# A change to a kernel

A Trainium2 kernel in raw Bass. Each change is traced through the code before it is run; then its result is given, and at the end why.

## The inputs

From the reference program:

~~~python
D_MODEL = 1024
BATCH = 1
SEQ = 256
DEPTH = 1
HEAD_DIM = 64
N_HEADS_MOBA = 8
N_HEADS_RWKV = 8
W_MOBA = N_HEADS_MOBA * HEAD_DIM
W_RWKV = N_HEADS_RWKV * HEAD_DIM
MOBA_BLOCK = 256
MOBA_TOPK = 3
Q_CHUNK = 32
NUM_BUCKETS = 32
MAX_DISTANCE = 1024
D_FF = 2816
DECAY_LORA = 64
AAA_LORA = 64
GATE_LORA = 160
RMS_EPS = 1e-6
GN_EPS = HEAD_DIM * 1e-5
IN_COLS = 3 * W_MOBA + 3 * W_RWKV + 2 * D_MODEL
kernel_name = "hybrid_moba_rwkv7_macaron"
_drawn_inputs = setup_inputs
def setup_inputs(seed: int = 0) -> dict:
    key = jax.random.key(seed)
    ks = iter(jax.random.split(key, 48))
    L, D = DEPTH, D_MODEL
    nrm = lambda shape, s: s * jax.random.normal(next(ks), shape, jnp.float32)
    uni = lambda shape, lo, hi: jax.random.uniform(next(ks), shape, jnp.float32, lo, hi)
    return {
        "x": jax.random.normal(next(ks), (BATCH, SEQ, D), jnp.float32),
        "rel_bias": nrm((NUM_BUCKETS, N_HEADS_MOBA), 0.1),
        "norm_ffn1": 1.0 + nrm((L, D), 0.05),
        "ffn1_gate": _dense(next(ks), (L, D, D_FF), D),
        "ffn1_up": _dense(next(ks), (L, D, D_FF), D),
        "ffn1_down": _dense(next(ks), (L, D_FF, D), D_FF),
        "norm_mix": 1.0 + nrm((L, D), 0.05),
        "w_in": _dense(next(ks), (L, D, IN_COLS), D),
        "mix_rkv": uni((L, 3, W_RWKV), 0.0, 1.0),
        "mix_wag": uni((L, 3, D), 0.0, 1.0),
        "w_lora_a": _dense(next(ks), (L, D, DECAY_LORA), D),
        "w_lora_b": _dense(next(ks), (L, DECAY_LORA, W_RWKV), DECAY_LORA, 0.1),
        "w0": uni((L, W_RWKV), -6.5, -1.5),
        "a_lora_a": _dense(next(ks), (L, D, AAA_LORA), D),
        "a_lora_b": _dense(next(ks), (L, AAA_LORA, W_RWKV), AAA_LORA, 0.1),
        "a0": nrm((L, W_RWKV), 0.1),
        "g_lora_a": _dense(next(ks), (L, D, GATE_LORA), D),
        "g_lora_b": _dense(next(ks), (L, GATE_LORA, W_RWKV), GATE_LORA),
        "k_k": 0.85 + nrm((L, W_RWKV), 0.05),
        "k_a": 1.0 + nrm((L, W_RWKV), 0.05),
        "r_k": nrm((L, N_HEADS_RWKV, HEAD_DIM), 0.1),
        "ln_x_w": 1.0 + nrm((L, W_RWKV), 0.05),
        "ln_x_b": nrm((L, W_RWKV), 0.02),
        "proj_a": _dense(next(ks), (L, W_MOBA, D), W_MOBA),
        "proj_b": _dense(next(ks), (L, W_RWKV, D), W_RWKV),
        "w_out": _dense(next(ks), (L, D, D), D),
        "norm_ffn2": 1.0 + nrm((L, D), 0.05),
        "ffn2_gate": _dense(next(ks), (L, D, D_FF), D),
        "ffn2_up": _dense(next(ks), (L, D, D_FF), D),
        "ffn2_down": _dense(next(ks), (L, D_FF, D), D_FF),
        "norm_final": 1.0 + nrm((D,), 0.05),
    }
def setup_inputs(seed=0):
    import zlib
    import numpy as np
    out = dict(_drawn_inputs(seed))
    spreads = {}
    factors = {'rel_bias': 6.669,
     'w_lora_a': 8.0,
     'w_lora_b': 8.0,
     'a_lora_a': 4.762,
     'a_lora_b': 4.783,
     'a0': 4.563,
     'k_k': 5.559,
     'k_a': 3.994,
     'ln_x_w': 4.118,
     'ln_x_b': 8.0,
     'norm_ffn2': 2.935}
    for name, (base, spread) in spreads.items():
        noise = np.random.default_rng([zlib.crc32(name.encode()), seed]).standard_normal(out[name].shape)
        drawn = base * np.exp(spread * noise) if base else spread * noise
        out[name] = __import__('jax').numpy.asarray(drawn.astype(out[name].dtype))
    for name, factor in factors.items():
        out[name] = (out[name] * factor).astype(out[name].dtype)
    return out
~~~

## The kernel

This version passes the check below. Parts that the changes do not touch are left out, as marked.

~~~python
from contextlib import ExitStack
import concourse.bass as bass
from concourse import mybir
import numpy as np
F32 = mybir.dt.float32
F32R = mybir.dt.float32r
ALU = mybir.AluOpType
ACT = mybir.ActivationFunctionType
P = 128
T = 256
D = 1024
KD = D // P
FF = 2816
FT = FF // P
W = 256
H = 8
HD = 64
WM = H * HD
HT = WM // P
C = 64
NCH = T // C
# ... lines 22 to 34 left out
N_GATE = N_V + WM // W
N_PROJ = N_GATE + 2 * D // W
# ... lines 37 to 41 left out
for _name, _cols in (("norm_ffn1", KD), ("norm_mix", KD), ("norm_ffn2", KD), ("norm_final", KD),
                     ("mix_wag", 3 * KD), ("mix_rkv", 3 * HT), ("w0", HT), ("a0", HT), ("k_k", HT),
# ... lines 44 to 53 stand in the diff
def shape_constants():
# ... lines 55 to 73 stand in the diff
    exact = NB // 2
    large = exact + (np.log(np.maximum(n, exact).astype(np.float32) / np.float32(exact))
                     / np.float32(np.log(MAXD / exact)) * np.float32(NB - exact)).astype(np.int32)
    bucket = np.where(n < exact, n, np.minimum(large, NB - 1))
# ... lines 78 to 89 left out
z_done a_done g_done sig_w a_ready g_ready decay_ready scan_inputs
dve_chain kk_sq_in kk_sq kk_ss kk_norm kk_inv kk_spread kk_scaled rkk_ready rkk_sum rk_wide rk_spread bonus_done
# ... lines 92 to 101 stand in the diff
def trunk(nc, A, consts, out):
    bias_dram = nc.dram_tensor("bias_rows", (H, 384), F32, kind="Internal").ap()
    with ExitStack() as ctx:
        def sb(name, shape, dt=F32, scope=ctx):
# ... lines 106 to 112 stand in the diff
        x = sb("x", [P, KD, T])
        cst = sb("cst", [P, C_ALL])
# ... lines 115 to 117 left out
        rstd = sb("rstd", [P, T + 2])
        bias_sb = sb("bias_sb", [H, 384])
# ... lines 120 to 125 stand in the diff
            return vec[:, VECS[name][0] + i:VECS[name][0] + i + 1]
        with ExitStack() as sc:
# ... lines 128 to 138 left out
        with ExitStack() as mix:
            def mb(name, shape, dt=F32, scope=mix):
                return sb(name, shape, dt, scope)
# ... lines 142 to 149 left out
            aa = mb("aa", [P, HT, T])
            AR = mb("AR", [P, 2, HT, T])
            kt = mb("kt", [P, HT, T])
# ... lines 153 to 158 left out
            dpc = one[:, :, 0:C]
# ... lines 160 to 186 left out
            with ExitStack() as sc:
# ... lines 188 to 191 left out
                stat = mb("stat", [P, H, 8], scope=sc)
            with ExitStack() as sc:
# ... lines 194 to 210 stand in the diff
                pa = mb("pa", [P, 2, 2, T], scope=sc)
                mg = mb("mg", [P, KD, T], scope=sc)
# ... lines 213 to 219 stand in the diff
                  A["ffn2_gate"][0].rearrange("(c p) f -> p c f", p=P)]
# ... lines 221 to 230 left out
        def vector_rows(engine, name, signal):
            (at, cols), src = VECS[name], A[name]
            flat = {1: "d -> d", 2: "l d -> (l d)", 3: "l a d -> (l a d)"}[len(src.shape)]
            src = (src if len(src.shape) == 1 else src.rearrange(flat)).rearrange("(c p) -> c p", p=P)
            engine.dma_start(vec_rows[at:at + cols, :], src).then_inc(signal, 16)
        block = ctx.enter_context(nc.Block())
        @block.sync
        def _(sp):
# ... lines 239 to 247 left out
            for f, base, down in FFN:
# ... lines 249 to 264 left out
                if f == 0:
# ... lines 266 to 276 left out
                    with sp.Fori(0, D // W // 2) as i:
                        for s in range(2):
                            cols = bass.ds(i * (2 * W) + s * W, W)
# ... lines 280 to 296 left out
        def _(pool):
            def squares(q, signal, first, step, pairs=4):
                for c in range(pairs):
                    pool.wait_ge(signal, first + c * step)
                    pair = x[:, 2 * c:2 * c + 2]
# ... lines 302 to 331 left out
            def mixed(which, dst, signal):
# ... lines 333 to 336 left out
                nc.gpsimd.tensor_tensor(dst, dst, h_m[:, :, 1:T + 1], ALU.add).then_inc(signal, 1)
            mixed(0, xa0, sg["xw_ready"])
            pool.wait_ge(sg["tw_done"], 1)
            mixed(2, xa0, sg["xg_ready"])
# ... lines 341 to 346 stand in the diff
        def _(act):
            def hi(n, half, slot, kts=KD):
# ... lines 349 to 351 left out
                nc.scalar.activation(whi[slot][:, 0:kts], raw[slot][:, 0:kts], ACT.Copy).then_inc(sg["hi_ready"], 1)
            def hi_at(n, kts=KD):
                hi(n, landings(n), n % 2, kts)
            def rms_root(q, cols=slice(0, T + 2)):
                act.wait_ge(sg["mean_sq"], q + 1)
                nc.scalar.activation(rstd[:, cols], bank[4][:, cols], ACT.Sqrt,
                                     bias=cst[:, C_EPS:C_EPS + 1]).then_inc(sg["rms_ready"], 1)
# ... lines 359 to 435 left out
            for c in range(6, 20):
# ... lines 437 to 455 left out
                if c in (10, 11):
                    act.wait_ge(sg["bias_flip"], c - 9)
                    for q in range(2 * (c - 10), 2 * (c - 10) + 2):
                        nc.scalar.activation(bias[:, 2 * q:2 * q + 2],
                                             bank[4 + q % 2][:].rearrange("p (h t) -> p h t", h=2),
                                             ACT.Copy).then_inc(sg["bias_ready"], 1)
                if c >= 11:
                    attend(c - 11)
            for q in range(4):
# ... lines 465 to 468 left out
                dst = AX[:, 0, :, 0:HD] if arr is None else arr[:, 0].rearrange("p (h n) -> p h n", n=HD)
                nc.scalar.activation(dst, bank[0][:].rearrange("p (h n) -> p h n", n=HD),
                                     ACT.Copy).then_inc(sg["vt_ready"], 1)
            def norm_square(J):
                ts = slice(J * P, (J + 1) * P)
                act.wait_ge(sg["gdiff"], J + 1)
                nc.scalar.activation(tmp[:, :, ts], yy[:, :, ts], ACT.Square).then_inc(sg["gsq"], 1)
            def norm_root(J):
                act.wait_ge(sg["gvar"], J + 1)
# ... lines 478 to 513 stand in the diff
                    norm_root(1)
                act.wait_ge(sg["yb_ready"], J + 1)
                nc.scalar.activation(ybhi[:, :, J * P:(J + 1) * P], kt[:, :, J * P:(J + 1) * P],
                                     ACT.Copy).then_inc(sg["yb_hi"], 1)
            def hi_half(c, half):
                if half == 0:
                    act.wait_ge(w_landed[c % 2], 16 * landings(N_PROJ + c))
                    act.wait_ge(sg["proj_a"], c - 1)
                else:
                    act.wait_ge(sg["multiplied"], N_PROJ + c - 1)
                ks_ = slice(half * HT, (half + 1) * HT)
                nc.scalar.activation(whi[c % 2][:, ks_], raw[c % 2][:, ks_],
                                     ACT.Copy).then_inc(sg["hi_ready"] if half else sg["pa_hi"], 1)
# ... lines 527 to 554 left out
        def _(dve):
            chain = [0]
            def link(ins):
                chain[0] += 1
                ins.then_inc(sg["dve_chain"], 1)
                dve.wait_ge(sg["dve_chain"], chain[0])
            def lo(n, slot, kts=KD):
                dve.wait_ge(sg["hi_ready"], n + 1)
                nc.vector.tensor_tensor(wlo[slot][:, 0:kts], raw[slot][:, 0:kts],
                                        whi[slot][:, 0:kts].bitcast(F32), ALU.subtract).then_inc(sg["lo_ready"], 1)
# ... lines 565 to 798 left out
            for q in range(4):
# ... lines 800 to 803 left out
                dve.wait_ge(sg["vt_done"], 2 * q + 2)
# ... lines 805 to 811 stand in the diff
                nc.vector.tensor_tensor(yy[:, :, ts], yy[:, :, ts],
                                        bank[NORM_BANKS[J][0]][:].rearrange("p (j t) -> p j t", j=HT),
                                        ALU.subtract).then_inc(sg["gdiff"], 1)
            def norm_scale(J):
                dve.wait_ge(sg["gstd"], J + 1)
                link(nc.vector.reciprocal(gs[:, H:2 * H], gs[:, 0:H]))
                nc.vector.tensor_copy(gx[:].rearrange("p j (a n) -> p (j a) n", a=2),
                                      gs[:, H:2 * H].unsqueeze(2).to_broadcast([P, H, HD])).then_inc(sg["gscale"], 1)
            def norm_apply(J):
                ts = slice(J * P, (J + 1) * P)
                dve.wait_ge(sg["gspread"], J + 1)
                link(nc.vector.tensor_tensor(yy[:, :, ts], yy[:, :, ts],
                                             bank[NORM_BANKS[J][0]][:].rearrange("p (j t) -> p j t", j=HT), ALU.mult))
                dve.wait_ge(sg["bonus_done"], 3)
                for j in range(HT):
                    last = nc.vector.scalar_tensor_tensor(out=yy[:, j, ts], in0=yy[:, j, ts], scalar=v("ln_x_w", j),
                                                          in1=k[:, j, ts], op0=ALU.mult, op1=ALU.add)
                link(last)
# ... lines 830 to 901 stand in the diff
                    norm_apply(1)
                dve.wait_ge(sg["yb_hi"], J + 1)
                ts = slice(J * P, (J + 1) * P)
                nc.vector.tensor_tensor(yblo[:, :, ts], kt[:, :, ts], ybhi[:, :, ts].bitcast(F32),
                                        ALU.subtract).then_inc(sg["yb_lo"], 1)
            dve.wait_ge(sg["gate_sigmoid"], 8)
            def gated_a(c):
                dve.wait_ge(sg["proj_a"], c + 1)
                link(nc.vector.tensor_tensor(pa[:, c % 2], gates[:, 2 * c:2 * c + 2], bank2(2 * (c % 2)), ALU.mult))
            def lo_half(c, half):
                if half == 0:
                    dve.wait_ge(sg["pa_hi"], c - 1)
                else:
                    dve.wait_ge(sg["hi_ready"], N_PROJ + c + 1)
# ... lines 916 to 958 left out
        def _(pe):
            mm = nc.tensor.matmul
            def part(dst, lhsT, rhs, start=False):
                return mm(dst, lhsT, rhs, start=start, stop=True, skip_group_check=True)
# ... lines 963 to 1091 left out
            for j in range(HT):
                dst = bank[4 + j // 2][:, (j % 2) * T:(j % 2 + 1) * T]
# ... lines 1094 to 1098 left out
            def attend(i):
                if i < H:
                    j, bs = i // 2, slice(64 * (i % 2), 64 * (i % 2) + 64)
# ... lines 1102 to 1118 left out
                if i >= 2:
                    h = i - 2
                    j, bs = h // 2, slice(64 * (h % 2), 64 * (h % 2) + 64)
# ... lines 1122 to 1130 left out
            for c in range(10, 12):
                pe.wait_ge(sg["lo_ready"], N_RKV + c + 1)
                pe.wait_ge(sg["mix_taken"], c - 1)
                for j in range(2):
                    ts = slice(j * P, (j + 1) * P)
                    dst = bank[c % 2][:, j * T:(j + 1) * T]
# ... lines 1137 to 1157 left out
            for q in range(4):
                if q == 1:
                    attend(9)
                for J in range(2):
                    if q:
                        pe.wait_ge((sg["vt_ready"], sg["tok_ready"])[J], q)
                    else:
                        pe.wait_ge(sg["mix_taken"], 20)
                    for j in range(HT):
                        src = (vv[:, j], AR[:, 0, j], bc[:, j], kc[:, j])[q]
# ... lines 1168 to 1174 stand in the diff
                pe.wait_ge(sg["gsq"], J + 1)
                for j in range(HT):
                    last = part(bank[NORM_BANKS[J][1]][:, 2 * j:2 * j + 2], tmp[:, j, J * P:(J + 1) * P],
                                mat("head_mean")[:, 0:P:HD], j == 0)
                last.then_inc(sg["gvar"], 1)
            def norm_spread(J):
                pe.wait_ge(sg["gscale"], J + 1)
                for j in range(HT):
# ... lines 1183 to 1293 stand in the diff
                    pe.wait_ge(sg["lo_ready"], N_PROJ + c + 1)
                if m == 0 and c >= 2:
                    pe.wait_ge(sg["pa_lo"], c - 1)
                    pe.wait_ge(sg["merged"], c - 1)
                s = c % 2
                for j in range(HT):
                    last = three(bank[2 * s][:, m * T:(m + 1) * T], s, j, slice(m * P, (m + 1) * P),
# ... lines 1301 to 1312 stand in the diff
                s = c % 2
                if c >= 2:
                    proj_a(c, 0)
                    proj_a(c, 1)
                    pe.wait_ge(sg["lo_ready"], N_PROJ + c + 1)
# ... lines 1318 to 1362 left out
~~~

## The check

Each version is built for the chip and then run in the instruction-level simulator with its race detector on. The run must end, and the outputs must be finite and agree with the reference within bounds. A version can fail by a data race, a semaphore race, a deadlock, NaN or inf, wrong values, a read of memory that it has not written, or a refusal by the build. The simulator fills memory that was never written with NaN and refuses most reads of bytes that still belong to an earlier tile.

## Change 1, to the kernel above

~~~diff
--- before.py
+++ after.py
@@ -44,10 +44,11 @@
                      ("k_a", HT), ("r_k", HT), ("ln_x_w", HT), ("ln_x_b", HT)):
     VECS[_name] = (sum(c for _, c in VECS.values()), _cols)
 NVEC = sum(c for _, c in VECS.values())
-CONSTS = ("ident", "flip", "mean_d", "head_sum", "head_mean", "low_a", "low_r", "g2", "lev2", "lev4",
-          "lev8", "lev16", "lev32")
+CONSTS = ("ident", "flip", "mean_d", "head_sum", "head_mean")
 CCOL = {name: i * P for i, name in enumerate(CONSTS)}
-C_SUI, C_EPS = len(CONSTS) * P, len(CONSTS) * P + HD
+CHUNK = ("sui", "low_a", "low_r", "g2", "lev2", "lev4", "lev8", "lev16", "lev32")
+KCOL = {name: len(CONSTS) * P + i * C for i, name in enumerate(CHUNK)}
+C_SUI, C_EPS = KCOL["sui"], len(CONSTS) * P + len(CHUNK) * C
 C_HOT = C_EPS + 2
 C_NEG = C_HOT + 384
 C_ALL = C_NEG + 384
@@ -55,19 +56,19 @@
     c = np.zeros((P, C_ALL), np.float32)
     i = np.arange(P)[:, None]
     j = np.arange(P)[None, :]
-    same = i // C == j // C
     eye = i == j
     mats = {
         "ident": eye, "flip": i + j == P - 1, "mean_d": np.full((P, P), 1.0 / D),
         "head_sum": i // HD == j // HD, "head_mean": (i // HD == j // HD) / HD,
-        "low_a": same & (i < j), "low_r": same & (i <= j),
-        "g2": eye | ((i // 2 == j // 2) & (i < j)),
     }
-    for b in (2, 4, 8, 16, 32):
-        mats[f"lev{b}"] = eye | ((i // (2 * b) == j // (2 * b)) & (i // b % 2 == 1) & (j // b % 2 == 0))
     for name, m in mats.items():
         c[:, CCOL[name]:CCOL[name] + P] = m
-    c[:, C_SUI:C_SUI + HD] = i % HD == np.arange(HD)[None, :]
+    a, b = i % C, np.arange(C)[None, :]
+    inner = {"sui": a == b, "low_a": a < b, "low_r": a <= b, "g2": (a // 2 == b // 2) & (a > b)}
+    for n in (2, 4, 8, 16, 32):
+        inner[f"lev{n}"] = (a == b) | ((a // (2 * n) == b // (2 * n)) & (a // n % 2 == 1) & (b // n % 2 == 0))
+    for name, m in inner.items():
+        c[:, KCOL[name]:KCOL[name] + C] = m
     c[:, C_EPS], c[:, C_EPS + 1] = RMS_EPS, GN_EPS
     dist = T - 1 - np.arange(384)
     n = np.maximum(dist, 0)
@@ -92,10 +93,10 @@
 ab_ready v_ready kc_ready
 s_done logits negmax exp_done prob_ready pt_done pt_ready pv_done ya_hi ya_lo
 vt_done vt_ready tok_done tok_ready
-pair_done pair_ready n_ready g2_ready t2_done
-u_done iu_ready tt_done level_done t2_ready inv_ready invT_ready
-x1_done as_done as_ready rh_done rh_ready phi_done phi_ready st_done st_ready
-y_done y_ready gmean gdiff gsq gvar gstd gscale gspread yb_ready yb_hi yb_lo
+aa_pair tt_pair kt_pair n_masked n_ready tt_masked tt_eye nr_raw kk_raw nr_ready kk_ready
+u_done t_done iu_ready x_done x_ready g_ready2 inv_done inv_ready
+x1_done x1_ready as_done as_ready as_ready_act rh_done rh_ready in_done phi_done phi_ready psi_ready y_in
+st_done st_ready y_done y_ready gmean gdiff gsq gvar gstd gscale gspread yb_ready yb_hi yb_lo
 proj_a pa_hi pa_lo merged m_hi m_lo x_mix
 final_T final_copied final_copied_act out_stored
 """.split()
@@ -106,7 +107,8 @@
             return scope.enter_context(nc.sbuf_tensor(name, shape, dt))
         sg = {n: ctx.enter_context(nc.semaphore(n)) for n in SIGNALS}
         w_landed = [ctx.enter_context(nc.semaphore(f"w_landed{i}")) for i in range(2)]
-        bank = [ctx.enter_context(nc.psum_tensor(f"bank{i}", [P, 512], F32)) for i in range(8)]
+        two = [ctx.enter_context(nc.psum_tensor(f"two{i}", [P, 2, 512], F32)) for i in range(4)]
+        bank = [two[i // 2][:, i % 2] for i in range(8)]
         raw = [sb(f"w_raw{i}", [P, KD, W]) for i in range(2)]
         whi = [sb(f"w_hi{i}", [P, KD, W], F32R) for i in range(2)]
         wlo = [sb(f"w_lo{i}", [P, KD, W], F32R) for i in range(2)]
@@ -120,6 +122,16 @@
         idle = sb("idle", [P, 2])
         def mat(name):
             return cst[:, CCOL[name]:CCOL[name] + P]
+        def inner(name):
+            return cst[:, KCOL[name]:KCOL[name] + C].unsqueeze(1).to_broadcast([P, H, C])
+        def inner4(name):
+            return cst[:, KCOL[name]:KCOL[name] + C].unsqueeze(1).unsqueeze(1).to_broadcast([P, 2, HT, C])
+        def joined(t):
+            return t.rearrange("p s j t -> p (s j) t")
+        def half_banks(i):
+            return two[i][:, :, 0:HT * C].rearrange("p s (j t) -> p s j t", t=C)
+        def paired(i, kind):
+            return two[i][:].rearrange("p s (j a t) -> p a s j t", j=HT, a=2)[:, kind]
         ident, flip = mat("ident"), mat("flip")
         rstd2 = rstd[:, 0:T].unsqueeze(1).to_broadcast([P, 2, T])
         def v(name, i):
@@ -194,17 +206,18 @@
                 vt = mb("vt", [P, 2, WM], scope=sc)
                 bct = mb("bct", [P, 2, WM], scope=sc)
                 kct = mb("kct", [P, 2, WM], scope=sc)
-                NR = mb("NR", [P, H, 2, P], scope=sc)
-                KK = mb("KK", [P, H, 2, P], scope=sc)
-                G = mb("G", [P, H, P], scope=sc)
-                TT = mb("TT", [P, H, P], scope=sc)
-                IU = mb("IU", [P, H, P], scope=sc)
+                NR = mb("NR", [P, 2, 2, 2, HT, C], scope=sc)
+                KK = mb("KK", [P, 2, 2, 2, HT, C], scope=sc)
+                G = mb("G", [P, 2, 2, HT, C], scope=sc)
+                TI = mb("TI", [P, 2, 2, 2, HT, C], scope=sc)
+                TT, IU = TI[:, 0], TI[:, 1]
                 phi = mb("phi", [P, 2, 2, HT, C], scope=sc)
-                state = mb("state", [P, NCH, HT, C], scope=sc)
+                psi = mb("psi", [P, 2, 2, HT, C], scope=sc)
+                state = mb("state", [P, 2, HT, C], scope=sc)
                 AX = mb("AX", [P, 2, H, P], scope=sc)
+                AS = TI[:].rearrange("p a J s j t -> p (a J s j t)").rearrange("p (J h n) -> p J h n", J=2, n=P)
                 gs = mb("gs", [P, 2 * H], scope=sc)
                 gx = mb("gx", [P, HT, P], scope=sc)
-                AS = IU
             with ExitStack() as sc:
                 ybhi = mb("ybhi", [P, HT, T], F32R, scope=sc)
                 yblo = mb("yblo", [P, HT, T], F32R, scope=sc)
@@ -213,7 +226,7 @@
                 mhi = mb("mhi", [P, KD, T], F32R, scope=sc)
                 mlo = mb("mlo", [P, KD, T], F32R, scope=sc)
         h_m1 = h_m[:, :, 1:T + 1]
-        NORM_BANKS = ((0, 1), (4, 5))
+        NORM_BANKS = ((4, 5), (6, 7))
         FINAL = ((0, 1), (5, 6))
         yy = r
         gate_w = [A["ffn1_gate"][0].rearrange("(c p) f -> p c f", p=P),
@@ -341,6 +354,19 @@
             pool.wait_ge(sg["xa_ready"], KD)
             pool.wait_ge(sg["xg_ready"], KD + 1)
             pool.dma_start(bias_w[:], bass.AP(bias_dram.tensor, 0, [[1, P], [384, H], [1, T]])).then_inc(sg["bias_in"], 16)
+            for J in range(2):
+                pool.wait_ge(sg["n_masked"], J + 1)
+                nc.gpsimd.tensor_tensor(joined(NR[:, 0, J]), joined(NR[:, 0, J]), inner("sui"), ALU.add)\
+                    .then_inc(sg["n_ready"], 1)
+            for J in range(2):
+                pool.wait_ge(sg["nr_raw"], J + 1)
+                nc.gpsimd.tensor_tensor(joined(NR[:, 1, J]), joined(NR[:, 1, J]), inner("low_r"), ALU.mult)\
+                    .then_inc(sg["nr_ready"], 1)
+            for a, name in enumerate(("low_a", "low_r")):
+                for J in range(2):
+                    pool.wait_ge(sg["kk_raw"], 2 * J + 2)
+                    nc.gpsimd.tensor_tensor(joined(KK[:, a, J]), joined(KK[:, a, J]), inner(name), ALU.mult)\
+                        .then_inc(sg["kk_ready"], 1)
             squares(2, sg["x_mix"], 1, 1)
             squares(3, sg["x_ffn_odd"], 2 + KD // 2, 1, 3)
         @block.scalar
@@ -478,36 +504,44 @@
                 nc.scalar.activation(gs[:, 0:H], bank[NORM_BANKS[J][1]][:, 0:H], ACT.Sqrt,
                                      bias=cst[:, C_EPS + 1:C_EPS + 2]).then_inc(sg["gstd"], 1)
             for J in range(2):
-                for g in range(2):
-                    hs = slice(4 * g, 4 * g + 4)
-                    act.wait_ge(sg["t2_done"], 2 * J + g + 1)
-                    nc.scalar.activation(TT[:, hs], bank[6 + g][:].rearrange("p (h n) -> p h n", n=P),
-                                         ACT.Copy).then_inc(sg["t2_ready"], 1)
-                if J:
-                    norm_square(0)
-                for lev in range(5):
-                    if J and lev == 2:
-                        norm_root(0)
-                    for g in range(2):
-                        hs = slice(4 * g, 4 * g + 4)
-                        act.wait_ge(sg["level_done"], J * 10 + lev * 2 + g + 1)
-                        nc.scalar.activation(G[:, hs], bank[6 + g][:].rearrange("p (h n) -> p h n", n=P),
-                                             ACT.Copy).then_inc(sg["invT_ready"], 1)
-                for g in range(2):
-                    act.wait_ge(sg["as_done"], 2 * J + g + 1)
-                    nc.scalar.activation(AS[:, 4 * g:4 * g + 4], bank[2 + g][:].rearrange("p (h n) -> p h n", n=P),
-                                         ACT.Copy).then_inc(sg["as_ready"], 1)
-                if J == 0:
+                act.wait_ge(sg["n_masked"], J + 1)
+                nc.scalar.activation(NR[:, 1, J], paired(J, 1), ACT.Copy).then_inc(sg["nr_raw"], 1)
+            for J in range(2):
+                act.wait_ge(sg["kt_pair"], J + 1)
+                for s_ in range(2):
+                    nc.scalar.activation(KK[:, :, J, s_], two[2 + J][:, s_].rearrange("p (j a t) -> p a j t", j=HT, a=2),
+                                         ACT.Copy).then_inc(sg["kk_raw"], 1)
+            for lev in range(5):
+                for J in range(2):
+                    act.wait_ge(sg["t_done"], 2 * lev + J + 1)
+                    nc.scalar.activation(G[:, J], half_banks(2 + J), ACT.Copy).then_inc(sg["g_ready2"], 1)
+                if lev == 0:
                     hi_at(N_PROJ + 1)
                     act.wait_ge(sg["mix_taken"], 20)
-                    for i in range(8):
+                else:
+                    for i in range(2 * (lev - 1), 2 * lev):
                         gate = gates[:, 2 * i:2 * i + 2]
                         nc.scalar.activation(gate, gate, ACT.Sigmoid).then_inc(sg["gate_sigmoid"], 1)
-                act.wait_ge(sg["y_done"], J + 1)
-                for b in range(2):
-                    nc.scalar.activation(yy[64 * b:64 * b + 64, :, J * P:(J + 1) * P],
-                                         bank[b][64 * b:64 * b + 64, :].rearrange("p (j t) -> p j t", t=P),
-                                         ACT.Copy).then_inc(sg["y_ready"], 1)
+            for c in range(2):
+                cs = slice(64 * c, 64 * c + 64)
+                act.wait_ge(sg["x1_done"], 1)
+                for J in range(2):
+                    nc.scalar.activation(AX[cs, J, :, HD:P], two[2 + J][cs, c].rearrange("p (h n) -> p h n", n=HD),
+                                         ACT.Copy).then_inc(sg["x1_ready"], 1)
+            for J in range(2):
+                act.wait_ge(sg["as_done"], J + 1)
+                nc.scalar.activation(AS[0:64, J].rearrange("p (s h) n -> p s (h n)", s=2), two[2 * J][0:64],
+                                     ACT.Copy).then_inc(sg["as_ready_act"], 1)
+            act.wait_ge(sg["phi_done"], 1)
+            for c in range(2):
+                nc.scalar.activation(psi[:, c], bank[5 + 2 * c].rearrange("p (J j n) -> p J j n", J=2, n=C),
+                                     ACT.Copy).then_inc(sg["psi_ready"], 1)
+            for c in range(2):
+                nc.scalar.activation(yy[:].rearrange("p j (J c t) -> p c J j t", J=2, c=2)[:, c],
+                                     bank[2 + c].rearrange("p (J j t) -> p J j t", J=2, t=C),
+                                     ACT.Copy).then_inc(sg["y_in"], 1)
+            norm_square(0)
+            norm_root(0)
             for J in range(2):
                 if J:
                     norm_square(1)
@@ -805,7 +839,6 @@
                 arr = (vt, None, bct, kct)[q]
                 dst = AX[:, 1, :, 0:HD] if arr is None else arr[:, 1].rearrange("p (h n) -> p h n", n=HD)
                 nc.vector.tensor_copy(dst, bank[1][:].rearrange("p (h n) -> p h n", n=HD)).then_inc(sg["tok_ready"], 1)
-            eye4 = ident.unsqueeze(1).to_broadcast([P, 4, P])
             def norm_centre(J):
                 ts = slice(J * P, (J + 1) * P)
                 dve.wait_ge(sg["gmean"], J + 1)
@@ -830,72 +863,64 @@
                 dve.wait_ge(sg["g_ready"], 2)
                 nc.vector.tensor_tensor(kt[:, :, ts], yy[:, :, ts], gg[:, :, ts], ALU.mult).then_inc(sg["yb_ready"], 1)
             for J in range(2):
-                def mask(name, n):
-                    return mat(name).unsqueeze(1).to_broadcast([P, n, P])
-                for q in range(8):
-                    dve.wait_ge(sg["pair_done"], 8 * J + q + 1)
-                    par, pos, dst = q % 2, q // 2 % 2, (NR, KK)[q // 4]
-                    heads = dst[:, 4 * pos + par:4 * pos + par + 3:2]
-                    src = bank[2 + q % 4][:].rearrange("p (h a t) -> p h a t", h=2, a=2)
-                    nc.vector.tensor_tensor(heads[:, :, 0], src[:, :, 0], mask("low_a", 2), ALU.mult)
-                    nc.vector.tensor_tensor(heads[:, :, 1], src[:, :, 1], mask("low_r", 2),
-                                            ALU.mult).then_inc(sg["pair_ready"], 1)
-                    if q == 3:
-                        dve.wait_ge(sg["pair_ready"], 8 * J + 4)
-                        for g in range(2):
-                            hs = slice(4 * g, 4 * g + 4)
-                            nc.vector.tensor_tensor(NR[:, hs, 0], NR[:, hs, 0], eye4, ALU.add).then_inc(sg["n_ready"], 1)
-                        for g in range(2):
-                            hs = slice(4 * g, 4 * g + 4)
-                            dve.wait_ge(sg["n_ready"], 2 * J + g + 1)
-                            nc.vector.tensor_tensor(G[:, hs], NR[:, hs, 0], mask("g2", 4), ALU.mult).then_inc(sg["g2_ready"], 1)
-                if J:
-                    norm_centre(0)
-                for lev in range(5):
-                    if J and lev == 3:
-                        norm_scale(0)
-                    for g in range(2):
-                        hs = slice(4 * g, 4 * g + 4)
-                        dve.wait_ge(sg["u_done"], J * 10 + lev * 2 + g + 1)
-                        nc.vector.tensor_tensor(IU[:, hs], bank[4 + g][:].rearrange("p (h n) -> p h n", n=P),
-                                                mask(f"lev{2 << lev}", 4), ALU.mult).then_inc(sg["iu_ready"], 1)
+                dve.wait_ge(sg["aa_pair"], J + 1)
+                nc.vector.tensor_tensor(NR[:, 0, J], paired(J, 0), inner4("low_a"), ALU.mult).then_inc(sg["n_masked"], 1)
+                dve.wait_ge(sg["tt_pair"], J + 1)
+                nc.vector.tensor_tensor(TT[:, J], half_banks(2 + J), inner4("g2"), ALU.mult).then_inc(sg["tt_masked"], 1)
+                dve.wait_ge(sg["tt_masked"], J + 1)
+                nc.vector.tensor_tensor(joined(TT[:, J]), joined(TT[:, J]), inner("sui"), ALU.add).then_inc(sg["tt_eye"], 1)
+            for lev in range(5):
+                for J in range(2):
+                    dve.wait_ge(sg["u_done"], 2 * lev + J + 1)
+                    nc.vector.tensor_tensor(IU[:, J], half_banks(J), inner4(f"lev{2 << lev}"), ALU.mult)\
+                        .then_inc(sg["iu_ready"], 1)
+                for J in range(2):
                     if lev < 4:
-                        for g in range(2):
-                            hs = slice(4 * g, 4 * g + 4)
-                            dve.wait_ge(sg["tt_done"], J * 8 + lev * 2 + g + 1)
-                            nc.vector.tensor_copy(TT[:, hs], bank[2 + g][:].rearrange("p (h n) -> p h n", n=P))\
-                                .then_inc(sg["inv_ready"], 1)
-                dve.wait_ge(sg["x1_done"], J + 1)
-                nc.vector.tensor_copy(AX[:, J, :, HD:P], bank[2][:].rearrange("p (h n) -> p h n", n=HD))\
-                    .then_inc(sg["tok_ready"], 1)
-                if J:
-                    norm_apply(0)
-                dve.wait_ge(sg["rh_done"], J + 1)
-                rs = AR[:, 1, :, J * P:(J + 1) * P]
-                nc.vector.tensor_tensor(rs, bank[5][:].rearrange("p (j t) -> p j t", t=P), rs, ALU.add)\
+                        dve.wait_ge(sg["x_done"], 2 * lev + J + 1)
+                        nc.vector.tensor_copy(TT[:, J], half_banks(J)).then_inc(sg["x_ready"], 1)
+                    else:
+                        dve.wait_ge(sg["inv_done"], J + 1)
+                        nc.vector.tensor_copy(G[:, J], half_banks(J)).then_inc(sg["inv_ready"], 1)
+            lo(N_PROJ + 1, 1)
+            for J in range(2):
+                dve.wait_ge(sg["as_done"], J + 1)
+                nc.vector.tensor_copy(AS[64:128, J].rearrange("p (s h) n -> p s (h n)", s=2), two[2 * J + 1][64:128])\
+                    .then_inc(sg["as_ready"], 1)
+            for c in range(2):
+                dve.wait_ge(sg["rh_done"], 1)
+                rs = AR[:, 1].rearrange("p j (J c t) -> p c J j t", J=2, c=2)[:, c]
+                nc.vector.tensor_tensor(rs, bank[c].rearrange("p (J j t) -> p J j t", J=2, t=C), rs, ALU.add)\
                     .then_inc(sg["rh_ready"], 1)
-                if J == 0:
-                    lo(N_PROJ + 1, 1)
-                dve.wait_ge(sg["phi_done"], J + 1)
-                for c in range(2):
-                    src = bank[6 + c][:].rearrange("p (a j n) -> p a j n", a=2, j=HT)
-                    ends = dpc.rearrange("p (j q) n -> p j q n", q=NCH)[:, :, 2 * J + c]
-                    nc.vector.tensor_tensor(phi[:, c, 0], src[:, 0], ends, ALU.add)
-                    last = nc.vector.tensor_copy(phi[:, c, 1], src[:, 1])
-                    if J == 0 and c == 0:
-                        nc.vector.tensor_copy(state[:, 1], src[:, 1])
-                last.then_inc(sg["phi_ready"], 1)
-                dve.wait_ge(sg["phi_ready"], J + 1)
-                for c in range(2):
-                    q = 2 * J + c
-                    if 1 <= q <= 2:
-                        dve.wait_ge(sg["st_done"], q)
-                        for b in range(2):
-                            bs = slice(64 * b, 64 * b + 64)
-                            nc.vector.tensor_tensor(state[bs, q + 1], phi[bs, c, 1],
-                                                    bank[2 + b][bs, 0:HT * C].rearrange("p (j n) -> p j n", n=C),
-                                                    ALU.add).then_inc(sg["st_ready"], 1)
+            dve.wait_ge(sg["phi_done"], 1)
+            for c in (1, 0):
+                ends = dpc.rearrange("p (j J c) n -> p c J j n", J=2, c=2)[:, c]
+                nc.vector.tensor_tensor(phi[:, c], bank[4 + 2 * c].rearrange("p (J j n) -> p J j n", J=2, n=C), ends,
+                                        ALU.add).then_inc(sg["phi_ready"], 1)
+            def state_step(q):
+                dve.wait_ge(sg["psi_ready"], 2)
+                dve.wait_ge(sg["st_done"], q)
+                for b in range(2):
+                    bs = slice(64 * b, 64 * b + 64)
+                    nc.vector.tensor_tensor(state[bs, q - 1], psi[bs, q % 2, q // 2],
+                                            bank[b][bs, 0:HT * C].rearrange("p (j n) -> p j n", n=C),
+                                            ALU.add).then_inc(sg["st_ready"], 1)
+            def y_state(q, where):
+                dve.wait_ge(sg["y_in"], 2)
+                dve.wait_ge(sg["y_done"], q)
+                for b in range(2):
+                    bs = slice(64 * b, 64 * b + 64)
+                    ys = yy[bs, :, q * C:(q + 1) * C]
+                    nc.vector.tensor_tensor(ys, two[where][bs, b, 0:HT * C].rearrange("p (j t) -> p j t", t=C), ys,
+                                            ALU.add).then_inc(sg["y_ready"], 1)
+            state_step(1)
+            state_step(2)
+            y_state(1, 2)
+            y_state(2, 3)
+            y_state(3, 1)
+            norm_centre(0)
             norm_centre(1)
+            norm_scale(0)
+            norm_apply(0)
             norm_scale(1)
             for J in range(2):
                 if J:
@@ -1168,7 +1193,7 @@
                         last = nc.tensor.transpose(bank[J][:, j * P:(j + 1) * P], src[:, J * P:(J + 1) * P], ident)
                     last.then_inc(sg["vt_done"], 1)
             def norm_mean(J):
-                pe.wait_ge(sg["y_ready"], 2 * J + 2)
+                pe.wait_ge(sg["y_ready"], 4 * J + 2)
                 mm(bank[NORM_BANKS[J][0]][:], mat("head_mean"), yy[:, :, J * P:(J + 1) * P], start=True,
                    stop=True).then_inc(sg["gmean"], 1)
             def norm_var(J):
@@ -1183,111 +1208,129 @@
                     last = nc.tensor.transpose(bank[NORM_BANKS[J][0]][:, j * P:(j + 1) * P], gx[:, j], ident)
                 last.then_inc(sg["gspread"], 1)
             pe.wait_ge(sg["ya_lo"], HT)
-            for J in range(2):
-                sl = slice(J * P, (J + 1) * P)
-                pe.wait_ge(sg["ab_ready"], 2)
-                if J:
-                    pe.wait_ge(sg["st_ready"], 2)
-                for q in range(8):
-                    par, pos = q % 2, q // 2 % 2
-                    bs = slice(64 * par, 64 * par + 64)
-                    if q >= 4:
-                        pe.wait_ge(sg["pair_ready"], 8 * J + q - 3)
-                    for t in range(2):
-                        j = 2 * pos + t
-                        last = part(bank[2 + q % 4][:, t * 2 * P:(t + 1) * 2 * P], (aa, kt)[q // 4][bs, j, sl],
-                                    AR[bs, :, j, sl], t == 0)
-                    last.then_inc(sg["pair_done"], 1)
-                for g in range(2):
-                    pe.wait_ge(sg["g2_ready"], 2 * J + g + 1)
-                    for i in range(4):
-                        last = nc.tensor.transpose(bank[6 + g][:, i * P:(i + 1) * P], G[:, 4 * g + i], ident)
-                    last.then_inc(sg["t2_done"], 1)
-                if J:
-                    norm_mean(0)
-                for lev in range(5):
-                    for g in range(2):
-                        if lev == 0:
-                            pe.wait_ge(sg["t2_ready"], 2 * J + g + 1)
-                            pe.wait_ge(sg["pair_ready"], 8 * J + 7 + g)
-                        else:
-                            pe.wait_ge(sg["inv_ready"], 8 * J + 2 * (lev - 1) + g + 1)
-                            for i in range(4):
-                                last = nc.tensor.transpose(bank[6 + g][:, i * P:(i + 1) * P], TT[:, 4 * g + i], ident)
-                            last.then_inc(sg["level_done"], 1)
-                        for i in range(4):
-                            last = part(bank[4 + g][:, i * P:(i + 1) * P], NR[:, 4 * g + i, 0], TT[:, 4 * g + i],
-                                        i == 0)
-                        last.then_inc(sg["u_done"], 1)
-                    if lev == 4:
-                        for h in range(H):
-                            last = part(bank[2][:, h * HD:(h + 1) * HD], KK[:, h, 0], vt[:, J, h * HD:(h + 1) * HD], h == 0)
-                        last.then_inc(sg["x1_done"], 1)
-                    for g in range(2):
-                        pe.wait_ge(sg["iu_ready"], 10 * J + 2 * lev + g + 1)
-                        if lev:
-                            pe.wait_ge(sg["invT_ready"], 10 * J + 2 * (lev - 1) + g + 1)
-                        for i in range(4):
-                            h = 4 * g + i
-                            if lev < 4:
-                                last = part(bank[2 + g][:, i * P:(i + 1) * P], G[:, h], IU[:, h], i == 0)
-                            else:
-                                last = part(bank[6 + g][:, i * P:(i + 1) * P], IU[:, h], G[:, h], i == 0)
-                        last.then_inc(sg["tt_done"] if lev < 4 else sg["level_done"], 1)
-                    if J and lev == 0:
-                        norm_var(0)
-                    if J and lev == 3:
-                        norm_spread(0)
-                pe.wait_ge(sg["tok_ready"], 5 + J)
-                for g in range(2):
-                    pe.wait_ge(sg["invT_ready"], 10 * J + 8 + g + 1)
-                    for i in range(4):
-                        last = part(bank[2 + g][:, i * P:(i + 1) * P], G[:, 4 * g + i], AX[:, J, 4 * g + i], i == 0)
-                    last.then_inc(sg["as_done"], 1)
+            pe.wait_ge(sg["ab_ready"], 2)
+            pe.wait_ge(sg["vt_ready"], 4)
+            pe.wait_ge(sg["tok_ready"], 4)
+            def halves(i):
+                return slice(64 * i, 64 * i + 64)
+            def slots(J):
+                for j in range(HT):
+                    for par in range(2):
+                        for c in range(2):
+                            cols = slice((2 * J + c) * C, (2 * J + c + 1) * C)
+                            yield j, par, c, cols
+            def pair(J, i, lhs, out_cols):
+                for j, par, c, cols in slots(J):
+                    last = part(two[i][halves(c), par, j * P:(j + 1) * P], lhs[halves(par), j, cols],
+                                AR[halves(par), :, j, cols], j == 0)
+                return last
+            for J in range(2):
+                pair(J, J, aa, P).then_inc(sg["aa_pair"], 1)
+                for j, par, c, cols in slots(J):
+                    last = part(two[2 + J][halves(c), par, j * C:(j + 1) * C], AR[halves(par), 0, j, cols],
+                                aa[halves(par), j, cols], j == 0)
+                last.then_inc(sg["tt_pair"], 1)
+            for J in range(2):
+                pe.wait_ge(sg["tt_masked"], J + 1)
+                pair(J, 2 + J, kt, P).then_inc(sg["kt_pair"], 1)
+            for lev in range(5):
+                for J in range(2):
+                    if lev == 0:
+                        pe.wait_ge(sg["n_ready"], J + 1)
+                        pe.wait_ge(sg["nr_raw"], J + 1)
+                        pe.wait_ge(sg["tt_eye"], J + 1)
+                    else:
+                        pe.wait_ge(sg["x_ready"], 2 * (lev - 1) + J + 1)
+                    for j, par, c, cols in slots(J):
+                        at = c ^ par if lev else par
+                        last = part(two[J][halves(c ^ par), c, j * C:(j + 1) * C], NR[halves(c), 0, J, par, j],
+                                    TT[halves(c), J, at, j], j == 0)
+                    last.then_inc(sg["u_done"], 1)
+                    if lev == 0:
+                        pe.wait_ge(sg["kk_raw"], 2 * J + 2)
+                    else:
+                        pe.wait_ge(sg["g_ready2"], 2 * (lev - 1) + J + 1)
+                    for j, par, c, cols in slots(J):
+                        at = c ^ par if lev else par
+                        last = part(two[2 + J][halves(c ^ par), c, j * C:(j + 1) * C], TT[halves(c), J, at, j],
+                                    cst[halves(c), C_SUI:C_SUI + C], j == 0)
+                    last.then_inc(sg["t_done"], 1)
+                for J in range(2):
+                    pe.wait_ge(sg["iu_ready"], 2 * lev + J + 1)
+                    pe.wait_ge(sg["g_ready2"], 2 * lev + J + 1)
+                    for j, par, c, cols in slots(J):
+                        x_ = c ^ par
+                        new, old = IU[halves(x_), J, c, j], G[halves(x_), J, c, j]
+                        lhs, rhs = (old, new) if lev < 4 else (new, old)
+                        last = part(two[J][halves(c), x_, j * C:(j + 1) * C], lhs, rhs, j == 0)
+                    last.then_inc(sg["x_done"] if lev < 4 else sg["inv_done"], 1)
+            pe.wait_ge(sg["kk_ready"], 2)
+            for J in range(2):
                 for h in range(H):
-                    if h % 4 == 0:
-                        pe.wait_ge(sg["as_ready"], 2 * J + h // 4 + 1)
-                    j, bs = h // 2, slice(64 * (h % 2), 64 * (h % 2) + 64)
-                    last = part(bank[5][bs, j * P:(j + 1) * P], AS[:, h, 0:HD], NR[:, h, 1], j == 0)
-                last.then_inc(sg["rh_done"], 1)
+                    for c in range(2):
+                        last = part(two[2 + J][halves(c), c, h * HD:(h + 1) * HD], KK[halves(c), 0, J, h % 2, h // 2],
+                                    vt[halves(c), J, h * HD:(h + 1) * HD], h == 0)
+            last.then_inc(sg["x1_done"], 1)
+            pe.wait_ge(sg["inv_ready"], 2)
+            pe.wait_ge(sg["x1_ready"], 4)
+            for J in range(2):
                 for h in range(H):
-                    j, bs, hc = h // 2, slice(64 * (h % 2), 64 * (h % 2) + 64), slice(h * HD, (h + 1) * HD)
                     for c in range(2):
-                        cs = slice(64 * c, 64 * c + 64)
-                        part(bank[6 + c][bs, j * C:(j + 1) * C], AS[cs, h, 0:HD], bct[cs, J, hc], j == 0)
+                        last = part(two[2 * J + c][halves(c), h // 4, h % 4 * P:(h % 4 + 1) * P],
+                                    G[halves(c), J, c ^ (h % 2), h // 2], AX[halves(c), J, h], h % 4 == 0)
+                last.then_inc(sg["as_done"], 1)
+            pe.wait_ge(sg["as_ready"], 2)
+            pe.wait_ge(sg["as_ready_act"], 2)
+            pe.wait_ge(sg["nr_ready"], 2)
+            for J in range(2):
                 for h in range(H):
-                    j, bs, hc = h // 2, slice(64 * (h % 2), 64 * (h % 2) + 64), slice(h * HD, (h + 1) * HD)
                     for c in range(2):
-                        cs = slice(64 * c, 64 * c + 64)
-                        psi = bank[6 + c][bs, (HT + j) * C:(HT + j + 1) * C]
-                        part(psi, bct[cs, J, hc], AS[cs, h, HD:P])
-                        last = part(psi, kct[cs, J, hc], vt[cs, J, hc])
-                last.then_inc(sg["phi_done"], 1)
-                if J:
-                    pe.wait_ge(sg["yb_ready"], 1)
+                        j, b = h // 2, J * HT + h // 2
+                        last = part(bank[c][halves(h % 2), b * C:(b + 1) * C], AS[halves(c), J, h, 0:HD],
+                                    NR[halves(c), 1, J, h % 2, j], b == 0)
+            last.then_inc(sg["rh_done"], 1)
+            pe.wait_ge(sg["kk_ready"], 4)
+            for J in range(2):
                 for h in range(H):
-                    j, bs, hc = h // 2, slice(64 * (h % 2), 64 * (h % 2) + 64), slice(h * HD, (h + 1) * HD)
-                    dst = bank[h % 2][bs, j * P:(j + 1) * P]
-                    part(dst, AS[:, h, HD:P], NR[:, h, 1], j == 0)
-                    part(dst, vt[:, J, hc], KK[:, h, 1])
-                pe.wait_ge(sg["phi_ready"], J + 1)
-                pe.wait_ge(sg["rh_ready"], J + 1)
-                for c in range(2):
-                    q = 2 * J + c
-                    if q == 0:
-                        continue
-                    if q >= 2:
-                        pe.wait_ge(sg["st_ready"], 2 * (q - 1))
-                    if q < NCH - 1:
-                        for h in range(H):
-                            j, bs = h // 2, slice(64 * (h % 2), 64 * (h % 2) + 64)
-                            last = part(bank[2 + h % 2][bs, j * C:(j + 1) * C], phi[bs, c, 0, j], state[bs, q, j],
-                                        j == 0)
-                        last.then_inc(sg["st_done"], 1)
-                    for h in range(H):
-                        j, bs = h // 2, slice(64 * (h % 2), 64 * (h % 2) + 64)
-                        last = part(bank[h % 2][bs, j * P + c * C:j * P + (c + 1) * C], state[bs, q, j],
-                                    AR[bs, 1, j, q * C:(q + 1) * C])
+                    for c in range(2):
+                        j, b = h // 2, J * HT + h // 2
+                        dst = bank[2 + c][halves(h % 2), b * C:(b + 1) * C]
+                        part(dst, AS[halves(c), J, h, HD:P], NR[halves(c), 1, J, h % 2, j], b == 0)
+                        part(dst, vt[halves(c), J, h * HD:(h + 1) * HD], KK[halves(c), 1, J, h % 2, j])
+            for J in range(2):
+                for h in range(H):
+                    for c in range(2):
+                        b, hc = J * HT + h // 2, slice(h * HD, (h + 1) * HD)
+                        part(bank[4 + 2 * c][halves(h % 2), b * C:(b + 1) * C], AS[halves(c), J, h, 0:HD],
+                             bct[halves(c), J, hc], b == 0)
+                for h in range(H):
+                    for c in range(2):
+                        b, hc = J * HT + h // 2, slice(h * HD, (h + 1) * HD)
+                        dst = bank[5 + 2 * c][halves(h % 2), b * C:(b + 1) * C]
+                        part(dst, bct[halves(c), J, hc], AS[halves(c), J, h, HD:P], b == 0)
+                        last = part(dst, kct[halves(c), J, hc], vt[halves(c), J, hc])
+            last.then_inc(sg["phi_done"], 1)
+            def start_of(q, b, j):
+                return psi[halves(b), 0, 0, j] if q == 1 else state[halves(b), q - 2, j]
+            pe.wait_ge(sg["rh_ready"], 2)
+            pe.wait_ge(sg["phi_ready"], 2)
+            pe.wait_ge(sg["psi_ready"], 2)
+            for q in range(1, NCH):
+                where = (2, 3, 1)[q - 1]
+                if q > 1:
+                    pe.wait_ge(sg["st_ready"], 2 * (q - 1))
+                if q < NCH - 1:
+                    for j in range(HT):
+                        for b in range(2):
+                            last = part(bank[b][halves(b), j * C:(j + 1) * C], phi[halves(b), q % 2, q // 2, j],
+                                        start_of(q, b, j), j == 0)
+                    last.then_inc(sg["st_done"], 1)
+                if q == NCH - 1:
+                    pe.wait_ge(sg["y_in"], 2)
+                for j in range(HT):
+                    for b in range(2):
+                        last = part(two[where][halves(b), b, j * C:(j + 1) * C], start_of(q, b, j),
+                                    AR[halves(b), 1, j, q * C:(q + 1) * C], j == 0)
                 last.then_inc(sg["y_done"], 1)
             def proj_a(c, m):
                 if m == 0 and c < 2:
@@ -1301,12 +1344,15 @@
                                  yahi[:, j], yalo[:, j], j == 0, j == HT - 1)
                 if m == 1:
                     last.then_inc(sg["proj_a"], 1)
+            norm_mean(0)
             norm_mean(1)
             proj_a(0, 0)
+            norm_var(0)
+            proj_a(0, 1)
             norm_var(1)
-            proj_a(0, 1)
+            norm_spread(0)
+            proj_a(1, 0)
             norm_spread(1)
-            proj_a(1, 0)
             proj_a(1, 1)
             pe.wait_ge(sg["yb_lo"], 2)
             for c in range(4):
~~~

### Trace

1. The hunks, in the diff's order.
 - Constants: five [128,128] matrices stay, and nine 64-column ones (`KCOL`) replace the rest.
 - `SIGNALS`: the scan semaphores are renamed.
 - PSUM: `two[0..3]` of [P,2,512], with `bank[i]` a view of it.
 - Helpers `inner`, `inner4`, `joined`, `half_banks`, `paired`.
 - SBUF: NR, KK, G and TI (TT, IU) hold both J; `psi` is new, `state` has 2 slots, `AS` lies over TI.
 - `NORM_BANKS` becomes ((4,5),(6,7)).
 - Pool: masks on NR and KK.
 - ACT: the scan part is rewritten, then `norm_square(0)`, `norm_root(0)` ahead of the J loop.
 - DVE: the scan is rewritten, then the norm calls.
 - PE: `norm_mean` waits for `4 * J + 2`; the scan is rewritten; the tail order of the norm and `proj_a` calls is new.

2. Constants and space. `C_SUI` = 640, the chunk masks end at 640 + 576 = 1216, and `C_EPS` = 1216 against 1728 before: 512 fewer columns. NR, KK, G and TI keep 2048, 2048, 1024 and 2048 elements. `psi` adds 1024 and `state` drops from 1024 to 512. The net change is 0 bytes. PSUM stays at 4 × 4 KiB = 16 KiB per partition. No space fault.

3. Masks. `pair` puts aa's time on partitions and AR's on columns, so `low_a` with a < b is right. `tt_pair` swaps lhsT and rhs, so `g2` must use a > b, which it does; the "sui" add supplies the diagonal. `paired(J, 0)` yields [P,2,4,64], matching `NR[:, 0, J]`. Each DVE product has one PSUM input. Pool touches only SBUF and works on the same partitions it reads.

4. Do start flags or row tiles collide? In `pair`, `j == 0` starts once for each (bank par, half c), and row half par always goes to bank par. In the levels, row half c goes to bank c, with output half `c ^ par`. In the X product, row half `x_` goes to bank `x_`. The Trainium skill's PSUM page clears `has_written` per bank × written quadrants and forbids different row tiles in one bank at once. Each bank sees one row half per phase, and each half gets one start. Closed.

5. Level loop, J=0.
 - lev 0: `u_done` 1 after `n_ready` 1, `nr_raw` 1 and `tt_eye` 1. Both readers of two[0] (DVE `n_masked`, ACT `nr_raw`) are finished; ACT waits for `n_masked`, so they do not read one bank together.
 - The T product writes two[2] after `kk_raw` 2.
 - X writes two[0] after `iu_ready` 1 and `g_ready2` 1.
 - lev 2: U waits for `x_ready` 3, T for `g_ready2` 3, X for `iu_ready` 5.
 - lev 4: X posts `inv_done` 1, and DVE copies into G after PE has read the old G.
 The slot index holds too: T leaves its block at partition half `c ^ par`, slot c, and X reads `G[halves(x_), J, c, j]`.

6. Does `AS` overwrite TT or IU too soon? `as_done` follows PE's wait for `inv_ready` 2, which follows every PE read of TI; matmuls complete in program order by the skill's TensorE page. `AS[:, 0]` is exactly TT's 1024 elements and `AS[:, 1]` is IU's. ACT fills the lower half from two[2J], DVE the upper half from two[2J+1]. PE waits for `as_ready` 2 and `as_ready_act` 2. Closed.

7. State chain. Chunk 1 starts from `psi[..., 0, 0, j]`; `state_step(1)` writes state[0], which q=2 reads after `st_ready` 2; `state_step(2)` writes state[1], read at q=3 after `st_ready` 4. The y outputs go to two[2], two[3] and two[1], and the last waits for `y_in` 2, by which ACT has read banks 2 and 3. `y_ready` climbs 2, 4, 6, so `norm_mean(0)` (2) and `norm_mean(1)` (6) are met at the right points. `y_state(1, 2)` has released banks 4 and 5 before `norm_mean(0)` writes bank 4.

8. The ACT loop's side work: the sigmoids run for i = 0..7 over levels 1 to 4, so `gate_sigmoid` reaches 8. DVE's `lo(N_PROJ + 1, 1)` follows ACT's `hi_at(N_PROJ + 1)`, issued at level 0. No cycle here.

9. Norm tail: can the new orders on the three queues all proceed? ACT runs:
 - `norm_square(0)`: waits `gdiff` 1, posts `gsq` 1.
 - `norm_root(0)`: waits `gvar` 1, posts `gstd` 1.
 - loop J=0: `if J:` is skipped, then `act.wait_ge(sg["yb_ready"], J + 1)`, so `yb_ready` ≥ 1.
 - loop J=1: only here `norm_square(1)`, posting `gsq` 2.
 PE runs:
 - `norm_mean(0)`, `norm_mean(1)`, `proj_a(0, 0)`.
 - `norm_var(0)`: waits `gsq` 1, posts `gvar` 1.
 - `proj_a(0, 1)`.
 - `norm_var(1)`: `pe.wait_ge(sg["gsq"], J + 1)`, so `gsq` ≥ 2.
 - `norm_spread(0)`: posts `gspread` 1, after `norm_var(1)`.
 DVE runs:
 - `norm_centre(0)`, `norm_centre(1)`: `gdiff` 2.
 - `norm_scale(0)`: `gstd` 1 is there, posts `gscale` 1.
 - `norm_apply(0)`: `dve.wait_ge(sg["gspread"], J + 1)`, so ≥ 1; only its end posts `yb_ready` 1.

10. Is there another source for any of these counts? In the printed code `gsq` is raised only in `norm_square`, `gspread` only in `norm_spread`, and `yb_ready` only at the end of `norm_apply`. In the removed text `norm_spread(0)` sat inside PE's J=1 level loop, ahead of `norm_var(1)`, and `norm_apply(0)` inside DVE's. The move put it behind `norm_var(1)`, while ACT still keeps `norm_square(1)` behind `yb_ready` 1.

11. The cycle: PE at `norm_var(1)` holds `gsq` = 1 and needs 2. ACT would post 2 but stands at `yb_ready` ≥ 1 with the value 0. DVE would post it but stands at `gspread` ≥ 1 with the value 0. PE would post that only after `norm_var(1)`. Every wait is unconditional and each engine takes its stream in order, so no timing avoids it. Pool takes no part in these three counts.

12. Remaining places: `proj_a(0, ·)` uses bank 0 and `proj_a(1, ·)` bank 2, both free once `y_ready` is 6, and the norm banks 4 to 7 do not overlap them. The `proj_a` wait lines could not release `norm_var(1)`.

13. Weighing: the scan itself closes in masks, banks, aliases and counts, with no race found ahead of the tail. The three-engine cycle in the norm tail is certain on every schedule. The forecast is a hang, with PE at `gsq` 2, ACT at `yb_ready` 1 and DVE at `gspread` 1.

Verdict before the run: it deadlocks (chance of passing: 3 in 100).

### Result

The version deadlocked.

~~~text
DeadlockException: Deadlock detected!
simulate(): machine quiescent with 45 timeline(s) still parked — deadlock:
  core 0 I-1567: parked on SemWait { wait: SyncWait { sync_type: semaphore, id: 233, ant_name: Some("gspread"), wait_mode: sem_ge_imm, wait_value: Some(1), wait_reg: None }, receive_overhead_ns: 7 }
  core 0 I-4500: parked on SemWait { wait: SyncWait { sync_type: semaphore, id: 229, ant_name: Some("gsq"), wait_mode: sem_ge_imm, wait_value: Some(2), wait_reg: None }, receive_overhead_ns: 29 }
~~~

## Trying a fix

Steps 9 to 11 already name this cycle. I-1567 at `gspread` 1 is DVE in `norm_apply(0)`; I-4500 at `gsq` 2 is PE in `norm_var(1)`. The excerpt shows only these two of 45 parked timelines, so ACT's `yb_ready` wait is not among them.

~~~diff
--- before.py
+++ after.py
@@ -1350,6 +1350,6 @@
             norm_var(0)
             proj_a(0, 1)
+            norm_spread(0)
             norm_var(1)
-            norm_spread(0)
             proj_a(1, 0)
             norm_spread(1)
~~~

`norm_spread(0)` needs only `gscale` 1, which follows from `gvar` 1 and `gstd` 1. It then releases `yb_ready` 1, `gsq` 2 and `norm_var(1)` in turn. The swap also keeps `gs` and `gx` safe: their second writes follow `gvar` 2, now posted after PE has read `gx`. No count or space total moves. The risk is a fault that the hang hid, in the rewritten scan's values or in left-out tail lines; a pass is likelier. Chance of passing: 82 in 100.

The patched version passed the check.

The pass confirms that the order of the two calls closed the cycle, and that the scan and tail agree with the reference; the patched version was not run on a chip. It cures the fault. It gives up `norm_var(1)` standing ahead of the `gscale` 1 wait, an order that could not run as written, and leaves ACT's `norm_square(1)` behind `yb_ready` 1. No other printed place needs mending.

## Why change 1 failed

An engine does not pass an unmet wait in its own stream. Before the change `norm_spread(0)` stood inside PE's J=1 level loop, ahead of `norm_var(1)`. A chip would hang too, since the Trainium skill's page on debugging hangs lists unsatisfiable semaphore waits as a cause; not run there.

The trace in hindsight. The forecast was right, and steps 9 to 11 decided it. One detail of step 10 is false: in the removed text DVE's `norm_apply(0)` stood after the level loop of the J=1 pass, under its own `if J:`, not inside that loop. The cycle does not rest on it. Step 12 touches `proj_a` wait lines, but the verdict does not rest on them either. The simulator got as far as the norm tail, so no earlier wait deadlocked. The failing run never compared the scan's values; the patched version keeps that scan unchanged and passes, which bears out the part of step 13 that found it sound.

To carry over. When per-half helper calls are reordered on one engine's queue, write out the call order of every engine that exchanges semaphores with them and look for a second-half wait that now stands ahead of a first-half post on which the awaited count depends. Such a wait is harmless where the awaited count does not depend on that post, as `norm_mean(1)` ahead of `norm_var(0)` shows.
